# A change to a kernel

A Trainium2 kernel in Tile. Each change is traced through the code before it is run; then its result is given, and at the end why.

## The inputs

From the reference program:

~~~python
D_MODEL = 4096
BATCH = 1
SEQ = 256
DEPTH = 1
D_MIX = D_MODEL
D_ATTN = D_MIX // 2
HEAD_DIM = 128
N_HEADS = D_ATTN // HEAD_DIM
D_POOL = D_MIX - D_ATTN
POOL_SIZES = (2, 4, 8, 16)
N_POOL_GROUPS = len(POOL_SIZES)
POOL_GROUP_DIM = D_POOL // N_POOL_GROUPS
DILATED_PATTERNS = ((128, 1), (512, 4), (2048, 16))
Q_BLOCK = 128
EPS = 1e-6
kernel_name = "hybrid_dilated_attn_pool_adaln_block"
_drawn_inputs = setup_inputs
def setup_inputs(seed: int = 0) -> dict:
    key = jax.random.key(seed)
    ks = jax.random.split(key, 12)
    f32 = jnp.float32
    x = jax.random.normal(ks[0], (BATCH, SEQ, D_MODEL), f32)
    c = jax.random.normal(ks[1], (BATCH, D_MODEL), f32)
    norm_gain = 1.0 + 0.05 * jax.random.normal(ks[2], (DEPTH, D_MODEL), f32)
    w_ada = jax.random.normal(ks[3], (DEPTH, D_MODEL, 3 * D_MODEL), f32) * D_MODEL ** -0.5
    b_ada = 0.02 * jax.random.normal(ks[4], (DEPTH, 3 * D_MODEL), f32)
    n_in = 4 * D_ATTN + 2 * D_POOL
    w_in = jax.random.normal(ks[5], (DEPTH, D_MODEL, n_in), f32) * D_MODEL ** -0.5
    w_pool = jax.random.normal(ks[6], (DEPTH, N_POOL_GROUPS, POOL_GROUP_DIM, POOL_GROUP_DIM), f32) * POOL_GROUP_DIM ** -0.5
    pool_scale = 0.5 + 0.1 * jax.random.normal(ks[7], (DEPTH, D_POOL), f32)
    w_out = jax.random.normal(ks[8], (DEPTH, D_MIX, D_MODEL), f32) * D_MIX ** -0.5
    final_gain = 1.0 + 0.05 * jax.random.normal(ks[9], (D_MODEL,), f32)
    return {"x": x, "c": c, "norm_gain": norm_gain, "w_ada": w_ada, "b_ada": b_ada,
            "w_in": w_in, "w_pool": w_pool, "pool_scale": pool_scale,
            "w_out": w_out, "final_gain": final_gain}
def setup_inputs(seed=0):
    import zlib
    import numpy as np
    out = dict(_drawn_inputs(seed))
    spreads = {}
    factors = {'b_ada': 3.492}
    for name, (base, spread) in spreads.items():
        noise = np.random.default_rng([zlib.crc32(name.encode()), seed]).standard_normal(out[name].shape)
        drawn = base * np.exp(spread * noise) if base else spread * noise
        out[name] = __import__('jax').numpy.asarray(drawn.astype(out[name].dtype))
    for name, factor in factors.items():
        out[name] = (out[name] * factor).astype(out[name].dtype)
    return out
~~~

## The kernel

This version passes the check below.

~~~python
from contextlib import ExitStack
import concourse.bass as bass
import concourse.tile as tile
from concourse import mybir
from concourse._compat import with_exitstack
F32 = mybir.dt.float32
F32R = mybir.dt.float32r
AF = mybir.ActivationFunctionType
ALU = mybir.AluOpType
AX = mybir.AxisListType
P = 128
S = 256
NT = S // P
D = 4096
KT = D // P
CH = 512
N_HEADS = 16
HG = 4
NHG = N_HEADS // HG
E = 128
EPS = 1e-6
POOL_SIZES = (2, 4, 8, 16)
PATTERNS = ((128, 1), (512, 4), (2048, 16))
UNITS = (2,) * 16
NU = len(UNITS)
US = [sum(UNITS[:i]) for i in range(NU + 1)]
HB = 2
A0 = 1
WIN = 5
LAG = 2
RATES = (0.8, 0.8, 0.8, 0.5, 0.46, 0.5, 0.5, 0.5, 0.48, 0.5, 0.5, 0.54)
DEPTH = 3
HOLD = 1
EARLY = 4
XSTEP = 0.2
NFLIP = 6
GATE1 = 0.65
GATE2 = 0.79
PIECE = 2
HELD = 6
SPARE = 0
RAWB = 7
WHB = 3
WLB = 3
PSB = 2
PSMB = 4
LINE = 512
RAW = PIECE * CH
ADA_COST = 0.728 * PIECE
@with_exitstack
def tile_hybrid_block(
    ctx: ExitStack,
    tc: tile.TileContext,
    x: bass.AP,
    c: bass.AP,
    norm_gain: bass.AP,
    w_ada: bass.AP,
    b_ada: bass.AP,
    w_in: bass.AP,
    w_pool: bass.AP,
    pool_scale: bass.AP,
    w_out: bass.AP,
    final_gain: bass.AP,
    k_ident: bass.AP,
    k_att: bass.AP,
    k_band: bass.AP,
    out: bass.AP,
):
    nc = tc.nc
    PSUM = bass.MemoryType.PSUM
    const = ctx.enter_context(tc.tile_pool(name="const", bufs=1))
    accp = ctx.enter_context(tc.tile_pool(name="accp", bufs=1))
    strm = ctx.enter_context(tc.tile_pool(name="strm", bufs=2))
    def slot_a(shape, dtype=F32):
        return accp.tile(shape, dtype, name="sa", bufs=16, align_bytes=LINE)
    def slot_b(shape, dtype=F32):
        return accp.tile(shape, dtype, name="sb", bufs=8, align_bytes=LINE)
    ps = ctx.enter_context(tc.tile_pool(name="ps", bufs=PSB, space=PSUM))
    ps_m = ctx.enter_context(tc.tile_pool(name="ps_m", bufs=PSMB, space=PSUM))
    def misc():
        return ps_m.tile([P, CH], F32, name="psm")
    def raw_tile():
        return strm.tile([P, RAW], F32, name="raw", bufs=RAWB)
    x_v = x.rearrange("b (t p) d -> p (b t) d", p=P)
    out_v = out.rearrange("b (t p) d -> p (b t) d", p=P)
    wa_v = w_ada[0].rearrange("(k p) (three d) -> p k three d", p=P, three=3)
    wi_v = w_in[0].rearrange("(k p) n -> p k n", p=P)
    wo_v = w_out[0].rearrange("(k p) n -> p k n", p=P)
    ident = const.tile([P, P], F32, name="ident")
    colA = const.tile([P, P], F32, name="colA")
    colB = const.tile([P, 2 * KT], F32, name="colB")
    ones_m = const.tile([P, P], F32, name="ones_m")
    rows_b = ones_m
    cact = const.tile([P, KT], F32, name="cact")
    ones = const.tile([P, 1], F32, name="ones")
    gb = const.tile([P, KT], F32, name="gb")
    ssq = const.tile([P, NT, 8], F32, name="ssq")
    rr = const.tile([P, NT], F32, name="rr")
    h_cm = ExitStack()
    ada_cm = ExitStack()
    x_cm = ExitStack()
    hp = h_cm.enter_context(tc.tile_pool(name="hp", bufs=WIN, side="right"))
    adap = ada_cm.enter_context(tc.tile_pool(name="ada", bufs=2, side="right"))
    xp = x_cm.enter_context(tc.tile_pool(name="xp", bufs=1))
    xT = xp.tile([P, KT, S], F32, name="xT")
    rows = xp.tile([P, P], F32, name="rows")
    diag_r = xp.tile([P, NT, P], F32, name="diag_r")
    NR = 3 * KT + 16
    nc.sync.dma_start(out=rows[0:KT], in_=c.rearrange("b (k p) -> (b k) p", p=P))
    nc.sync.dma_start(out=ident, in_=k_ident)
    nc.vector.memset(ones, 1.0)
    pt = misc()
    nc.tensor.transpose(out=pt[:, 0:KT], in_=rows[0:KT], identity=ident[0:KT, 0:KT])
    nc.scalar.activation(out=cact, in_=pt[:, 0:KT], func=AF.Silu)
    gainc = colA[:, KT:2 * KT]
    psc = colA[:, 3 * KT:NR]
    def load_columns():
        nc.sync.dma_start(out=rows[KT:2 * KT], in_=norm_gain.rearrange("b (k p) -> (b k) p", p=P))
        nc.sync.dma_start(out=rows[3 * KT:NR], in_=pool_scale.rearrange("b (k p) -> (b k) p", p=P))
        nc.sync.dma_start(out=rows_b[0:2 * KT], in_=b_ada.rearrange("b (k p) -> (b k) p", p=P)[0:2 * KT])
        nc.vector.memset(rows[2 * KT:3 * KT], 0.0)
        pt = misc()
        nc.tensor.transpose(out=pt[:, 0:NR], in_=rows[0:NR], identity=ident[0:NR, 0:NR])
        nc.scalar.copy(out=colA[:, 0:NR], in_=pt[:, 0:NR])
        pt = misc()
        nc.tensor.transpose(out=pt[:, 0:2 * KT], in_=rows_b[0:2 * KT], identity=ident[0:2 * KT, 0:2 * KT])
        nc.vector.tensor_copy(colB, pt[:, 0:2 * KT])
        nc.vector.memset(ones_m, 1.0)
        nc.vector.scalar_tensor_tensor(out=gb, in0=colB[:, KT:2 * KT], scalar=1.0, in1=gainc,
                                       op0=ALU.add, op1=ALU.mult)
    def rms_scale(ss, dst):
        nc.vector.tensor_reduce(out=dst, in_=ss, axis=AX.X, op=ALU.add)
        nc.vector.tensor_scalar(out=dst, in0=dst, scalar1=1.0 / D, scalar2=EPS,
                                op0=ALU.mult, op1=ALU.add)
        nc.scalar.activation(out=dst, in_=dst, func=AF.Sqrt)
        nc.vector.reciprocal(out=dst, in_=dst)
    def ada_acc(acc, rt, kts, width, init=None):
        for i, kt in enumerate(kts):
            r = rt[:, i * width:(i + 1) * width]
            if kt == 0 and init is None:
                nc.vector.tensor_scalar(out=acc, in0=r, scalar1=cact[:, 0:1], scalar2=None, op0=ALU.mult)
            else:
                nc.vector.scalar_tensor_tensor(out=acc, in0=r, scalar=cact[:, kt:kt + 1],
                                               in1=init if kt == 0 else acc,
                                               op0=ALU.mult, op1=ALU.add)
    delayed = []
    def late_work(f, lag=None):
        delayed.append(f)
        while len(delayed) > (HOLD if lag is None else lag):
            delayed.pop(0)()
    def flush_work():
        while delayed:
            delayed.pop(0)()
    def ada_tasks(u, pool):
        w = 2 * UNITS[u] * P
        n = RAW // w
        cs = slice(US[u] * P, US[u + 1] * P)
        acc = []
        tasks = []
        for a in range(0, KT, n):
            kts = list(range(a, min(KT, a + n)))
            def f(kts=kts):
                if not acc:
                    acc.append(pool.tile([P, 2 * HB * P], F32, name="aacc")[:, 0:w])
                rt = raw_tile()
                m = len(kts)
                v = rt[:, 0:m * w].rearrange("p (n s d) -> p n s d", n=m, s=2)
                if m == 1:
                    nc.sync.dma_start(out=v[:, 0], in_=wa_v[:, kts[0], 0:2, cs])
                else:
                    for i in range(2):
                        nc.sync.dma_start(out=v[:, :, i], in_=wa_v[:, kts[0]:kts[-1] + 1, i, cs])
                late_work(lambda: ada_acc(acc[0], rt, kts, w))
            tasks.append(f)
        return acc, tasks
    hs = {}
    htile = {}
    def build_h(u, acc, pool, xT):
        flush_work()
        uk, k0 = UNITS[u], US[u]
        pc = misc()
        for j in range(2 * uk):
            nc.tensor.matmul(pc[:, j:j + 1], lhsT=acc[:, j * P:(j + 1) * P], rhs=ones, start=True, stop=True)
        s12 = const.tile([P, 2, HB], F32, name="s12", bufs=2)
        ks = slice(k0, k0 + uk)
        nc.vector.tensor_tensor(out=s12[:, 0, 0:uk], in0=pc[:, 0:uk], in1=colB[:, ks], op=ALU.add)
        nc.vector.tensor_tensor(out=s12[:, 1, 0:uk], in0=pc[:, uk:2 * uk], in1=gainc[:, ks], op=ALU.mult)
        nc.vector.tensor_tensor(out=s12[:, 1, 0:uk], in0=s12[:, 1, 0:uk], in1=gb[:, ks], op=ALU.add)
        for a in range(0, uk, 2):
            kk = k0 + a
            if kk % HB == 0:
                htile[kk // HB] = [pool.tile([P, HB, S], F32R, name=n, align_bytes=LINE) for n in ("hh", "hl")]
            hh, hl = [v[:, kk % HB:kk % HB + 2] for v in htile[kk // HB]]
            hf = strm.tile([P, 2, S], F32, name="hf")
            for i in range(2):
                nc.scalar.activation(out=hf[:, i], in_=xT[:, kk + i], func=AF.Identity,
                                     scale=s12[:, 1, a + i:a + i + 1], bias=s12[:, 0, a + i:a + i + 1])
            nc.scalar.copy(out=hh, in_=hf)
            nc.vector.tensor_tensor(out=hl, in0=hf, in1=hh.bitcast(F32), op=ALU.subtract)
            for i in range(2):
                hs[kk + i] = (hh[:, i], hl[:, i])
    count = [0]
    def split_piece(src, n, spare=False):
        rt = raw_tile()
        v = rt.rearrange("p (k n) -> p k n", n=CH)
        nc.sync.dma_start(out=v[:, 0:n], in_=src)
        if spare:
            wh, wl = [slot_a([P, PIECE, CH], F32R) for _ in range(2)]
        else:
            wh = strm.tile([P, PIECE, CH], F32R, name="wh", bufs=WHB, align_bytes=LINE)
            wl = strm.tile([P, PIECE, CH], F32R, name="wl", bufs=WLB, align_bytes=LINE)
        nc.scalar.copy(out=wh[:, 0:n], in_=v[:, 0:n])
        eng = nc.gpsimd if count[0] % 4 == 3 else nc.vector
        count[0] += 1
        eng.tensor_tensor(out=wl[:, 0:n], in0=v[:, 0:n], in1=wh[:, 0:n].bitcast(F32), op=ALU.subtract)
        return wh, wl
    def products(pt, hv, wh, wl, first, last):
        n = len(hv)
        seq = [(t, i, p, wh) for i in range(n) for t in range(NT) for p in range(2)]
        seq += [(t, i, 0, wl) for t in range(NT) for i in range(n)]
        for e, (t, i, p, w) in enumerate(seq):
            started = first and not any(q[0] == t for q in seq[:e])
            ended = last and not any(q[0] == t for q in seq[e + 1:])
            nc.tensor.matmul(pt[t], lhsT=hv[i][p][:, t * P:(t + 1) * P], rhs=w[:, i], start=started, stop=ended)
    chains = []
    pending = []
    hooks = []
    def tick(n):
        for f in hooks:
            f(n)
        for ch in list(chains):
            ch.pop(0)()
            if not ch:
                chains.remove(ch)
        if pending and len(chains) < DEPTH and not (chains and pending[0][0] == "alone"):
            ch = pending.pop(0)
            if ch[0] == "alone":
                ch.pop(0)
            ch.pop(0)()
            if ch:
                chains.append(ch)
    order = []
    for i in range(NHG):
        order += [i, 4 + i, 8 + i, 12 + i]
    for g in range(len(POOL_SIZES)):
        order += [16 + g, 20 + g]
    accs = {}
    def visit(ch, ka, kb):
        pt = ps.tile([P, NT, CH], F32, name="mm")
        npc = -(-(kb - ka) // PIECE)
        szs = [(kb - ka) // npc + (1 if i < (kb - ka) % npc else 0) for i in range(npc)]
        k = ka
        for n in szs:
            wh, wl = split_piece(wi_v[:, k:k + n, ch * CH:(ch + 1) * CH], n)
            hv = [hs[k + i] for i in range(n)]
            products([pt[:, t] for t in range(NT)], hv, wh, wl, k == ka, k + n == kb)
            k += n
            tick(n)
        if ka == 0:
            accs[ch] = (slot_b if 8 <= ch < 16 else slot_a)([P, NT, CH])
            nc.scalar.copy(out=accs[ch], in_=pt)
        else:
            nc.vector.tensor_tensor(out=accs[ch], in0=pt, in1=accs[ch], op=ALU.add)
    def merge(a, b):
        done = 0
        for i, f in enumerate(a):
            f()
            want = min(len(b), len(b) * (i + 1) // len(a))
            while done < want:
                b[done]()
                done += 1
    NCH = len(order)
    done = [0] * NCH
    used = [0] * NCH
    first = [ada_tasks(u, adap) for u in range(A0)]
    todo = [f for _, t in first for f in t]
    xs = []
    todo.insert(EARLY, load_columns)
    def load_x(q):
        xs.append(slot_b([P, NT, CH]))
        nc.sync.dma_start(out=xs[q], in_=x_v[:, :, q * CH:(q + 1) * CH])
        for t in range(NT):
            junk = strm.tile([P, 2, S], F32, name="hf").rearrange("p a s -> p (a s)")
            nc.scalar.activation(out=junk, in_=xs[q][:, t], func=AF.Square, accum_out=ssq[:, t, q:q + 1])
    def r_ready():
        rms_scale(ssq, rr)
        for t in range(NT):
            nc.vector.tensor_scalar(out=diag_r[:, t], in0=ident, scalar1=rr[:, t:t + 1], scalar2=None,
                                    op0=ALU.mult)
    def flip_x(q):
        for a in range(2):
            px = misc()
            for i in range(2):
                for t in range(NT):
                    nc.tensor.matmul(px[:, i * S + t * P:i * S + (t + 1) * P],
                                     lhsT=xs[q][:, t, (2 * a + i) * P:(2 * a + i + 1) * P], rhs=diag_r[:, t],
                                     start=True, stop=True)
            dst = xT[:, q * 4 + 2 * a:q * 4 + 2 * a + 2].rearrange("p k t -> p (k t)")
            nc.scalar.copy(out=dst, in_=px)
    nx = 0
    for i, f in enumerate(todo):
        f()
        while i >= EARLY and nx < 8 and (nx + 1) * XSTEP <= (i - EARLY + 1):
            load_x(nx)
            nx += 1
            if nx == 8:
                r_ready()
                for q in range(NFLIP):
                    flip_x(q)
    for u in range(A0):
        build_h(u, first[u][0][0], hp, xT)
    for q in range(NFLIP, 8):
        flip_x(q)
    state = {"ready": A0, "built": A0, "cur": ada_tasks(A0, adap), "credit": 0.0, "age": 0}
    def ada_hook(n):
        st = state
        st["credit"] += n * RATES[min(st["built"], len(RATES) - 1)]
        st["age"] += 1
        while st["cur"] and st["cur"][1] and st["credit"] > 0:
            if len(st["cur"][1]) == 1 and min(used) < ((US[st["built"] + 1] - 1) // HB - WIN + 1) * HB:
                st["credit"] = 0.0
                break
            st["cur"][1].pop(0)()
            st["credit"] -= ADA_COST
        if st["cur"] and not st["cur"][1]:
            u = st["built"]
            build_h(u, st["cur"][0][0], hp, xT)
            st["built"] += 1
            st["age"] = 0
            st["cur"] = ada_tasks(u + 1, adap) if u + 1 < NU else None
        if st["age"] >= LAG:
            st["ready"] = st["built"]
    hooks.append(ada_hook)
    ptr = 0
    while state["ready"] < NU:
        c = ptr % NCH
        ptr += 1
        ka, kb = done[c], US[state["ready"]]
        if ka < kb:
            done[c] = kb
            visit(order[c], ka, kb)
            used[c] = kb
        else:
            ada_hook(1.0)
    hooks.remove(ada_hook)
    x_cm.close()
    ada_cm.close()
    late = ctx.enter_context(tc.tile_pool(name="late", bufs=1, reuse_waits="tile"))
    def wide_tile(dtype):
        return late.tile([P, HG, S], dtype, name="tq", bufs=3, align_bytes=LINE)
    attc = late.tile([P, 2, 3 * P], F32, name="attc")
    band = late.tile([P, 4, 2 * P + 16], F32, name="band")
    nc.sync.dma_start(out=attc, in_=k_att)
    nc.sync.dma_start(out=band, in_=k_band)
    yh = [None] * 8
    yl = [None] * 8
    qT = {}
    ydone = [0] * 8
    def transposed(ch, scale):
        stages = []
        for hf in range(HG // 2):
            def f(hf=hf):
                if hf == 0:
                    qT[ch] = wide_tile(F32)
                pt = misc()
                for j in range(2):
                    hd = hf * 2 + j
                    for t in range(NT):
                        nc.tensor.transpose(out=pt[:, j * S + t * P:j * S + (t + 1) * P],
                                            in_=accs[ch][:, t, hd * E:(hd + 1) * E], identity=ident)
                nc.scalar.mul(out=qT[ch][:, 2 * hf:2 * hf + 2], in_=pt, mul=scale)
            stages.append(f)
        return stages
    def gating(i):
        sg = accs[12 + i]
        nc.scalar.activation(out=sg, in_=sg, func=AF.Silu)
        yh[i] = slot_a([P, HG, S], F32R)
        yl[i] = slot_a([P, HG, S], F32R)
    def head(i, j):
        v = accs[8 + i]
        sg = accs[12 + i]
        hd = i * HG + j
        hsl = slice(j * E, (j + 1) * E)
        slope = 2.0 ** (-8.0 * (hd + 1) / N_HEADS)
        k = {}
        def scores():
            qt, kt = qT[i], qT[4 + i]
            pt = misc()
            nc.tensor.matmul(pt[:, 0:P], lhsT=qt[:, j, 0:P], rhs=kt[:, j, 0:P], start=True, stop=True)
            nc.tensor.matmul(pt[:, P:3 * P], lhsT=qt[:, j, P:S], rhs=kt[:, j], start=True, stop=True)
            tt = late.tile([P, 3 * P], F32, name="sm", bufs=5)
            nc.vector.scalar_tensor_tensor(out=tt, in0=attc[:, 0], scalar=slope, in1=pt[:, 0:3 * P],
                                           op0=ALU.mult, op1=ALU.subtract)
            st = k["st"] = late.tile([P, 3, 2], F32, name="st", bufs=5)
            pr = k["pr"] = late.tile([P, 3 * P], F32, name="sm", bufs=5)
            for t, sl in ((0, slice(0, P)), (1, slice(P, 3 * P))):
                nc.vector.tensor_reduce(out=st[:, 0, t:t + 1], in_=tt[:, sl], axis=AX.X, op=ALU.min)
                nc.scalar.activation(out=pr[:, sl], in_=tt[:, sl], func=AF.Exp, scale=-1.0, bias=st[:, 0, t:t + 1])
            for t, sl in ((0, slice(0, P)), (1, slice(P, 3 * P))):
                nc.vector.scalar_tensor_tensor(out=pr[:, sl], in0=pr[:, sl], scalar=1.0, in1=attc[:, 1, sl],
                                               op0=ALU.mult, op1=ALU.mult, accum_out=st[:, 1, t:t + 1])
            nc.vector.reciprocal(out=st[:, 2], in_=st[:, 1])
        def flip():
            pt = misc()
            for b in range(3):
                nc.tensor.transpose(out=pt[:, b * P:(b + 1) * P], in_=k["pr"][:, b * P:(b + 1) * P], identity=ident)
            k["prT"] = late.tile([P, 3 * P], F32, name="sm", bufs=5)
            nc.scalar.copy(out=k["prT"], in_=pt[:, 0:3 * P])
        def mix():
            po = misc()
            prT = k["prT"]
            nc.tensor.matmul(po[:, 0:P], lhsT=prT[:, 0:P], rhs=v[:, 0, hsl], start=True, stop=True)
            nc.tensor.matmul(po[:, P:2 * P], lhsT=prT[:, P:2 * P], rhs=v[:, 0, hsl], start=True, stop=False)
            nc.tensor.matmul(po[:, P:2 * P], lhsT=prT[:, 2 * P:3 * P], rhs=v[:, 1, hsl], start=False, stop=True)
            y = k["y"] = late.tile([P, S], F32, name="y", bufs=2).rearrange("p (t e) -> p t e", e=E)
            for t in range(NT):
                nc.vector.scalar_tensor_tensor(out=y[:, t], in0=po[:, t * P:(t + 1) * P],
                                               scalar=k["st"][:, 2, t:t + 1], in1=sg[:, t, hsl],
                                               op0=ALU.mult, op1=ALU.mult)
        def store():
            pt = misc()
            for t in range(NT):
                nc.tensor.transpose(out=pt[:, t * P:(t + 1) * P], in_=k["y"][:, t], identity=ident)
            nc.scalar.copy(out=yh[i][:, j], in_=pt[:, 0:S])
            nc.vector.tensor_tensor(out=yl[i][:, j], in0=pt[:, 0:S], in1=yh[i][:, j].bitcast(F32), op=ALU.subtract)
            ydone[i] += 1
        return [scores, flip, mix, store]
    def pool_mix(g):
        u, gp = accs[16 + g], accs[20 + g]
        k = {}
        stages = []
        def gate_t(a):
            if a == 0:
                k["sg"] = wide_tile(F32)
            pt = misc()
            for j in range(2):
                cs = slice((2 * a + j) * P, (2 * a + j + 1) * P)
                for t in range(NT):
                    nc.tensor.transpose(out=pt[:, j * S + t * P:j * S + (t + 1) * P], in_=gp[:, t, cs], identity=ident)
            nc.scalar.activation(out=k["sg"][:, 2 * a:2 * a + 2], in_=pt, func=AF.Silu)
        def band_t(a):
            if a == 0:
                k["ph"] = wide_tile(F32R)
                k["pl"] = wide_tile(F32R)
            pt = misc()
            for j in range(2):
                cs = slice((2 * a + j) * P, (2 * a + j + 1) * P)
                o = j * S
                nc.tensor.matmul(pt[:, o:o + P], lhsT=u[:, 0, cs], rhs=band[:, g, 0:P], start=True, stop=True)
                nc.tensor.matmul(pt[:, o + P:o + S], lhsT=u[:, 1, cs], rhs=band[:, g, P:S], start=True, stop=False)
                nc.tensor.matmul(pt[:, o + P:o + P + 16], lhsT=u[:, 0, cs], rhs=band[:, g, S:S + 16],
                                 start=False, stop=True)
            c2 = slice(2 * a, 2 * a + 2)
            nc.scalar.copy(out=k["ph"][:, c2], in_=pt)
            nc.vector.tensor_tensor(out=k["pl"][:, c2], in0=pt.rearrange("p (c s) -> p c s", s=S),
                                    in1=k["ph"][:, c2].bitcast(F32), op=ALU.subtract)
        def lin():
            yh[4 + g] = slot_a([P, HG, S], F32R)
            yl[4 + g] = slot_a([P, HG, S], F32R)
            po = [misc(), misc()]
            wv = w_pool[0, g].rearrange("(k p) n -> p k n", p=P)
            w = [split_piece(wv[:, 2 * a:2 * a + 2], 2) for a in range(2)]
            for d in range(4):
                o = po[d // 2][:, (d % 2) * S:(d % 2 + 1) * S]
                ds = slice(d * P, (d + 1) * P)
                for c_ in range(4):
                    wh, wl = w[c_ // 2][0][:, c_ % 2, ds], w[c_ // 2][1][:, c_ % 2, ds]
                    ph, pl = k["ph"][:, c_], k["pl"][:, c_]
                    nc.tensor.matmul(o, lhsT=wh, rhs=ph, start=(c_ == 0), stop=False)
                    nc.tensor.matmul(o, lhsT=wh, rhs=pl, start=False, stop=False)
                    nc.tensor.matmul(o, lhsT=wl, rhs=ph, start=False, stop=(c_ == 3))
            for d in range(4):
                y = late.tile([P, S], F32, name="y", bufs=2)
                nc.vector.scalar_tensor_tensor(out=y, in0=po[d // 2][:, (d % 2) * S:(d % 2 + 1) * S],
                                               scalar=psc[:, g * 4 + d:g * 4 + d + 1],
                                               in1=k["sg"][:, d], op0=ALU.mult, op1=ALU.mult)
                nc.scalar.copy(out=yh[4 + g][:, d], in_=y)
                nc.vector.tensor_tensor(out=yl[4 + g][:, d], in0=y, in1=yh[4 + g][:, d].bitcast(F32), op=ALU.subtract)
                ydone[4 + g] += 1
        def both(f, g_, a):
            f(a)
            g_(a)
        return ["alone", lambda: both(band_t, gate_t, 0), lambda: both(band_t, gate_t, 1), lin]
    gates = {}
    bz = late.tile([P, CH], F32, name="bz")
    nc.gpsimd.memset(bz, 0.0)
    bg_v = b_ada[:, 2 * D:3 * D]
    def gate_tasks(sl, gpool):
        acc = []
        tasks = []
        for a in range(0, KT, PIECE):
            kts = list(range(a, min(KT, a + PIECE)))
            def f(kts=kts):
                if not acc:
                    acc.append(gpool.tile([P, CH], F32, name="gacc", bufs=1))
                    nc.sync.dma_start(out=bz[0:1], in_=bg_v[:, sl * CH:(sl + 1) * CH])
                rt = raw_tile()
                n = len(kts)
                v = rt[:, 0:n * CH].rearrange("p (k n) -> p k n", n=CH)
                nc.sync.dma_start(out=v, in_=wa_v[:, kts[0]:kts[0] + n, 2, sl * CH:(sl + 1) * CH])
                late_work(lambda: ada_acc(acc[0], rt, kts, CH, bz))
            tasks.append(f)
        def fin():
            flush_work()
            pg = misc()
            nc.tensor.matmul(pg, lhsT=ones_m, rhs=acc[0], start=True, stop=True)
            gates[sl] = late.tile([P, CH], F32, name="gt", bufs=6)
            nc.scalar.copy(out=gates[sl], in_=pg)
        tasks.append(fin)
        return tasks
    gate_q = []
    for sl in range(8):
        gate_q += gate_tasks(sl, strm)
    GPS = len(gate_q) // 8
    gst = {"rate": GATE1, "credit": 0.0}
    def gate_hook(n):
        gst["credit"] += gst["rate"] * n / PIECE
        while gate_q and gst["credit"] > 0:
            gate_q.pop(0)()
            gst["credit"] -= 1.0
    hooks.append(gate_hook)
    for c, ch in enumerate(order):
        visit(ch, done[c], KT)
        if ch < 4:
            pending.append(transposed(ch, 1.0 / E ** 0.5))
        elif ch < 8:
            pending.append(transposed(ch, 1.0))
        elif 12 <= ch < 16:
            i = ch - 12
            gating(i)
            pending.extend(head(i, j) for j in range(HG))
        elif ch >= 20:
            pending.append(pool_mix(ch - 20))
    h_cm.close()
    gst["rate"] = GATE2
    fin = ctx.enter_context(tc.tile_pool(name="fin", bufs=1, side="right", reuse_waits="tile"))
    xn = []
    ss2 = const.tile([P, NT, 8], F32, name="ss2")
    r2 = const.tile([P, NT], F32, name="r2")
    fg_v = final_gain.rearrange("(a n) -> a n", a=1)
    def need_gate(n):
        while len(gate_q) > GPS * (7 - n):
            gate_q.pop(0)()
    def prods_of_tile(pt, t, pieces, last):
        seq = []
        for hv, wh, wl in pieces:
            seq += [(hv[i][p], w[:, i]) for i in range(len(hv)) for p, w in ((0, wh), (1, wh), (0, wl))]
        for e, (h, w) in enumerate(seq):
            nc.tensor.matmul(pt[t], lhsT=h[:, t * P:(t + 1) * P], rhs=w, start=False,
                             stop=last and e == len(seq) - 1)
    def finish(t, fg):
        dst = r2[:, t:t + 1]
        rms_scale(ss2[:, t], dst)
        for n in range(8):
            v = xn[n][:, t]
            if n == 7:
                nc.vector.scalar_tensor_tensor(out=v, in0=v, scalar=dst, in1=fg, op0=ALU.mult, op1=ALU.mult)
            elif n % 2 == 0:
                nc.vector.tensor_scalar(out=v, in0=v, scalar1=dst, scalar2=None, op0=ALU.mult)
            else:
                nc.scalar.mul(out=v, in_=v, mul=dst)
            nc.sync.dma_start(out=out_v[:, t, n * CH:(n + 1) * CH], in_=v)
    def out_chunk(n):
        cs = slice(n * CH, (n + 1) * CH)
        if n < 7:
            pw = ps.tile([P, NT, CH], F32, name="mm")
            pt = [pw[:, t] for t in range(NT)]
        else:
            pt = [misc() for t in range(NT)]
        xn.append(slot_b([P, NT, CH]))
        nc.sync.dma_start(out=xn[n], in_=x_v[:, :, cs])
        fg = fin.tile([P, CH], F32, name="fg")
        nc.sync.dma_start(out=fg, in_=fg_v[:, cs].to_broadcast([P, CH]))
        k = 0
        held = []
        while k < KT:
            m = min(PIECE, KT - k)
            if k + 2 * PIECE >= KT > k + PIECE:
                need_gate(n)
            wh, wl = split_piece(wo_v[:, k:k + m, cs], m, n == 7 and KT - HELD * PIECE <= k < KT - SPARE * PIECE)
            while not all(ydone[kk // HG] == HG for kk in range(k, k + m)):
                tick(0)
            yv = [(yh[kk // 4][:, kk % 4], yl[kk // 4][:, kk % 4]) for kk in range(k, k + m)]
            if n == 7 and k + m > KT - HELD * PIECE:
                held.append((yv, wh, wl))
                prods_of_tile(pt, 0, held[-1:], k + m == KT)
            else:
                products(pt, yv, wh, wl, k == 0, k + m == KT)
            k += m
            tick(m)
        xc = xn[n]
        gt = gates[n]
        y = fin.tile([P, NT, CH], F32, name="yo")
        def close(tp):
            w = [P, tp.stop - tp.start, CH]
            src = pw if n < 7 else pt[tp.start].unsqueeze(1)
            nc.vector.tensor_tensor(out=y[:, tp], in0=src, in1=gt.unsqueeze(1).to_broadcast(w), op=ALU.mult)
            nc.vector.tensor_tensor(out=xc[:, tp], in0=y[:, tp], in1=xc[:, tp], op=ALU.add)
            for t in range(tp.start, tp.stop):
                nc.scalar.activation(out=y[:, t], in_=xc[:, t], func=AF.Square, accum_out=ss2[:, t, n:n + 1])
        if n < 7:
            close(slice(0, NT))
            nc.vector.tensor_tensor(out=xc, in0=xc, in1=fg.unsqueeze(1).to_broadcast([P, NT, CH]), op=ALU.mult)
        else:
            nc.scalar.activation(out=r2, in_=ss2[:, :, 6], func=AF.Sqrt)
            for t in range(NT):
                if t > 0:
                    prods_of_tile(pt, t, held, True)
                close(slice(t, t + 1))
                finish(t, fg)
    for n in range(8):
        out_chunk(n)
_INS = ['x', 'c', 'norm_gain', 'w_ada', 'b_ada', 'w_in', 'w_pool', 'pool_scale', 'w_out', 'final_gain']
_OUTS = [((1, 256, 4096), 'float32')]
def shape_constants():
    import numpy as np
    ident = np.eye(P, dtype=np.float32)
    t = np.arange(S)[:, None]
    s = np.arange(S)[None, :]
    cnt = np.zeros((S, S), np.float32)
    for window, dil in PATTERNS:
        cnt += ((t >= s) & (t - s <= window) & ((t - s) % dil == 0)).astype(np.float32)
    dist = np.where(cnt > 0, (t - s).astype(np.float32), np.float32(1e30))
    att = np.zeros((P, 2, 3 * P), np.float32)
    for i, m in enumerate((dist, cnt)):
        att[:, i, 0:P] = m[0:P, 0:P]
        att[:, i, P:] = m[P:, :]
    band = np.zeros((P, len(POOL_SIZES), 2 * P + 16), np.float32)
    for g, w in enumerate(POOL_SIZES):
        ti, to = np.arange(S)[:, None], np.arange(S)[None, :]
        m = ((ti <= to) & (ti > to - w)) / np.minimum(to + 1, w) - (ti == to)
        band[:, g, 0:P] = m[0:P, 0:P]
        band[:, g, P:S] = m[P:, P:]
        band[:, g, S:] = m[0:P, P:P + 16]
    return {"ident": ident, "att": att, "band": band}
def kernel(**inputs):
    import numpy as _np
    import concourse.bacc as _bacc
    import concourse.tile as _tile
    from concourse import mybir as _mybir
    from concourse.bass_utils import run_bass_kernel_spmd as _run
    nc = _bacc.Bacc("TRN2", target_bir_lowering=False, num_devices=1, dynamic_dma_scratch_size=1024)
    arrays, args = {}, []
    for name in _INS:
        a = _np.ascontiguousarray(inputs[name])
        arrays[f"in_{name}_dram"] = a
        args.append(nc.dram_tensor(f"in_{name}_dram", a.shape, _mybir.dt.from_np(a.dtype), kind="ExternalInput").ap())
    for name, a in shape_constants().items():
        arrays[f"in_const_{name}_dram"] = a
        args.append(nc.dram_tensor(f"in_const_{name}_dram", a.shape, _mybir.dt.from_np(a.dtype), kind="ExternalInput").ap())
    for i, (shape, dtype) in enumerate(_OUTS):
        dt = _mybir.dt.from_np(_np.dtype(dtype))
        args.append(nc.dram_tensor(f"out_{i}_dram", shape, dt, kind="ExternalOutput").ap())
    with _tile.TileContext(nc) as tc:
        tile_hybrid_block(tc, *args)
    r = _run(nc, [arrays], core_ids=[0])
    got = tuple(r.results[0][f"out_{i}_dram"] for i in range(len(_OUTS)))
    return got[0]
~~~

## The check

Each version is built for the chip and then run in the instruction-level simulator with its race detector on. The run must end, and the outputs must be finite and agree with the reference within bounds. A version can fail by a data race, a semaphore race, a deadlock, NaN or inf, wrong values, a read of memory that it has not written, or a refusal by the build. The simulator fills memory that was never written with NaN and refuses most reads of bytes that still belong to an earlier tile. Tile gives a tile its slot at its first write; tiles of one tag take their slots in the order in which the code first writes them, while other ready work may be reordered; a deadlock over slots is found when the kernel is built.

## Change 1, to the kernel above

~~~diff
--- before.py
+++ after.py
@@ -43,7 +43,7 @@
 WHB = 3
 WLB = 3
 PSB = 2
-PSMB = 4
+PSMB = 2
 LINE = 512
 RAW = PIECE * CH
 ADA_COST = 0.728 * PIECE
@@ -77,6 +77,7 @@
         return accp.tile(shape, dtype, name="sb", bufs=8, align_bytes=LINE)
     ps = ctx.enter_context(tc.tile_pool(name="ps", bufs=PSB, space=PSUM))
     ps_m = ctx.enter_context(tc.tile_pool(name="ps_m", bufs=PSMB, space=PSUM))
+    ps_a = ctx.enter_context(tc.tile_pool(name="ps_a", bufs=2, space=PSUM))
     def misc():
         return ps_m.tile([P, CH], F32, name="psm")
     def raw_tile():
@@ -161,7 +162,7 @@
             kts = list(range(a, min(KT, a + n)))
             def f(kts=kts):
                 if not acc:
-                    acc.append(pool.tile([P, 2 * HB * P], F32, name="aacc")[:, 0:w])
+                    acc.append(ps_a.tile([P, 2 * HB * P], F32, name="aacc")[:, 0:w])
                 rt = raw_tile()
                 m = len(kts)
                 v = rt[:, 0:m * w].rearrange("p (n s d) -> p n s d", n=m, s=2)
@@ -178,6 +179,9 @@
     def build_h(u, acc, pool, xT):
         flush_work()
         uk, k0 = UNITS[u], US[u]
+        psum_acc = acc
+        acc = adap.tile([P, 2 * HB * P], F32, name="aflat")
+        nc.scalar.copy(out=acc, in_=psum_acc)
         pc = misc()
         for j in range(2 * uk):
             nc.tensor.matmul(pc[:, j:j + 1], lhsT=acc[:, j * P:(j + 1) * P], rhs=ones, start=True, stop=True)
@@ -492,7 +496,7 @@
             kts = list(range(a, min(KT, a + PIECE)))
             def f(kts=kts):
                 if not acc:
-                    acc.append(gpool.tile([P, CH], F32, name="gacc", bufs=1))
+                    acc.append(ps_a.tile([P, 2 * HB * P], F32, name="aacc"))
                     nc.sync.dma_start(out=bz[0:1], in_=bg_v[:, sl * CH:(sl + 1) * CH])
                 rt = raw_tile()
                 n = len(kts)
@@ -502,8 +506,10 @@
             tasks.append(f)
         def fin():
             flush_work()
+            flat = gpool.tile([P, CH], F32, name="gacc", bufs=1)
+            nc.scalar.copy(out=flat, in_=acc[0])
             pg = misc()
-            nc.tensor.matmul(pg, lhsT=ones_m, rhs=acc[0], start=True, stop=True)
+            nc.tensor.matmul(pg, lhsT=ones_m, rhs=flat, start=True, stop=True)
             gates[sl] = late.tile([P, CH], F32, name="gt", bufs=6)
             nc.scalar.copy(out=gates[sl], in_=pg)
         tasks.append(fin)
~~~

### Trace

1. Hunks in order.
 - `PSMB` goes from 4 to 2: tag `psm` in pool `ps_m`, one bank per slot.
 - New PSUM pool `ps_a`, `bufs=2`.
 - In `ada_tasks`, tag `aacc` moves from SBUF pool `adap` to `ps_a`, shape [128, 512] fp32.
 - In `build_h`, a new SBUF tile `aflat` from `adap` receives `nc.scalar.copy(out=acc, in_=psum_acc)`, and the column matmuls read it.
 - In `gate_tasks`, the accumulator moves from `gacc` in `strm` to tag `aacc` in `ps_a`.
 - In `fin`, a new tile `flat` (tag `gacc`, one buffer) receives a ScalarE copy of the accumulator, and the `pg` matmul reads it.

2. PSUM space. `mm` is [128, 2, 512] fp32, 4 KiB, 2 banks, times 2 = 4 banks. `psm` takes 2 banks. `aacc` is 512 × 4 = 2 KiB, one bank, times 2 = 2. The sum is 8, and the Trainium skill's PSUM page gives 8 banks per partition. It fits exactly.

3. SBUF space. `adap` loses two 2 KiB `aacc` slots and gains two 2 KiB `aflat` slots. `gacc` keeps its one 2 KiB slot in `strm`. There is no growth.

4. Are the new operands legal? `ada_acc` on VectorE writes fp32 to `acc` in PSUM, with `in0=r` in SBUF, `in1=acc` in PSUM and the scalar in SBUF. The PSUM page permits one PSUM tensor input and 4-byte writes. For gates, `in1=init` is `bz` in SBUF for kt 0. The matmul operands `lhsT=acc` and `rhs=flat` are in SBUF after the copies. No GpSimd instruction or DMA touches `aacc`: the DMA beside the gate allocation goes to `bz`. All legal.

5. Are the bytes written before the read? In `ada_tasks`, w = 2·2·128 = 512, so the slice spans the whole tile, and kt 0 writes all 512 columns with `tensor_scalar`. `flush_work()` stands ahead of the copy in both `build_h` and `fin`, so all 16 accumulation tasks are issued first. `adap` is read by `build_h` as the enclosing name; it is opened before the first call and closed after the last unit. This closes.

6. `aacc` slots. Unit u is accumulated, copied by `build_h`, and only then does unit u+1 write. The gates follow the same pattern: `fin` of slice sl flushes before slice sl+1 begins, because `gate_q` is popped in order. Each accumulator is released by a copy that needs only an SBUF tile. One live at a time is enough, so two slots suffice.

7. `psm` with two slots, ordinary users. `transposed`, `scores`, `flip`, `mix`, `store`, `band_t`, `gate_t`, `flip_x`, `build_h` and `load_columns` each write one tile and read it out in the same stage. `lin` holds `po = [misc(), misc()]`, two slots, but its reads depend on `k["ph"]`, `k["pl"]`, `k["sg"]`, weights and `psc`; none needs a later `psm` tile. No cycle there.

8. The long-lived user is the last chunk: `pt = [misc() for t in range(NT)]` for n = 7. At k = 0 the test `n == 7 and k + m > KT - HELD * PIECE` is 2 > 20, false, so `products` writes both pt[0] and pt[1]. Both `psm` slots are therefore taken from k = 0. They are released by `close(slice(t, t + 1))`, after the k loop, which also reads `gt = gates[n]`, that is gates[7].

9. Does gates[7] need another `psm` tile after k = 0? `fin` does `pg = misc()` and then `nc.scalar.copy(out=gates[sl], in_=pg)`. The question is whether slice 7's `fin` is popped before chunk 7 begins. `gate_q` has 8 × (16 + 1) = 136 tasks, GPS = 17.

10. Pops before chunk 7, first the k-tiles left after the phase of `ada_hook`. Each unit needs 16 tasks × 1.456 = 23.3 credit. Divided by `RATES`: built 1 and 2 take 29.1 each, 3 takes 46.6, 4 takes 50.6, 5 to 7 take 46.6 each, 8 takes 48.5, 9 and 10 take 46.6 each, 11 to 15 take 43.1 each. The sum is about 653 k-tiles, and `LAG` adds about 4. Supply is 48 k-tiles per ready unit, ahead of consumption at each stage (29 of 48, 58 of 96, 105 of 144, 155 of 192), so idle calls are few. The hold on `min(used)` asks for a lag of four units while the lag at a unit's last task is at most three, so it does not bind. Of 24 × 32 = 768 k-tiles, about 111 remain for the visits with `gate_hook`.

11. Those give 111 × 0.65 / 2 ≈ 36 pops. Chunks 0 to 6 give 7 × 16 × 0.79 ≈ 88.5. The total is about 125 of 136 when chunk 7 starts. `need_gate(6)` demands only 7 × 17 = 119 done, and the natural count at that point is about 123, so it forces nothing more. `tick(0)` adds no credit. About ten tasks, slice 7's `fin` last among them, remain. Emptying the queue earlier would need roughly 30 more k-tiles in the visits, well outside the error of the estimate.

12. Within chunk 7, the hook adds 0.79 per piece, so by k = 28 about 11 more are popped, which covers the rest including `fin`. So slice 7's `pg` is first written after pt[0] and pt[1].

13. Slot trace. psm slot A: pt[0]; slot B: pt[1]; next in tag order: pg. The pg matmul waits for release of pt[0] or pt[1]. pt[0]'s release needs the `close(slice(0, 1))` multiply, whose `in1=gt` needs gates[7], which needs pg. pt[1]'s release needs its own close, with the same gates[7]. The cycle is closed and no reordering breaks it, since tiles of one tag are first written in code order. With four slots, pg had a third bank.

14. Remaining places. The gate accumulator in chunk 7 lives in `ps_a` and does not help pg. All heads and pool stages are finished in chunk 0 by the `ydone` loop, so no other `psm` user enters chunk 7. `flat` has one buffer, released by the pg matmul; it is waited on by nothing else after slice 7.

15. Weighing. Space, operand legality and write-before-read all close. The one fault is the slot cycle among pt[0], pt[1] and slice 7's pg over two `psm` slots. It holds on every schedule and is met when the kernel is built. The forecast is a deadlock.

Verdict before the run: it deadlocks (chance of passing: 4 in 100).

### Result

The version deadlocked.

~~~text
DeadlockException: Deadlock detected!
Tile psm_13082 (needed by I-13083, InstMatmult from kernel.py::512) is waiting for a slot of tag 'psm' (without tag= or offset=, a tile's tag is its name) of pool 'ps_m' (bufs=2); all of that tag's slots are held by psm_12832, psm_12833.
If the tiles on a line above must be live at the same time, raise bufs= for their tag or give some of them another tag.
  line 660, in kernel: with _tile.TileContext(nc) as tc:
~~~

## Trying a fix

Step 13 found this fault. psm_12832 and psm_12833 are chunk 7's pt[0] and pt[1]; psm_13082 is slice 7's pg, written by I-13083, with bufs=2 from `PSMB = 2`. The pg tile needs a bank outside `psm`; `aacc` has an idle second slot.

~~~diff
--- before.py
+++ after.py
@@ -509,5 +509,5 @@
             flat = gpool.tile([P, CH], F32, name="gacc", bufs=1)
             nc.scalar.copy(out=flat, in_=acc[0])
-            pg = misc()
+            pg = ps_a.tile([P, 2 * HB * P], F32, name="aacc")
             nc.tensor.matmul(pg, lhsT=ones_m, rhs=flat, start=True, stop=True)
             gates[sl] = late.tile([P, CH], F32, name="gt", bufs=6)
~~~

Tag `aacc` now alternates accumulator and pg. The accumulator is released by the copy to `flat`, pg by the copy to `gates[sl]`, so neither waits for chunk 7's close. PSUM stays at 4 + 2 + 2 = 8 banks. A pg could hold its slot while `gt` has no free buffer, but only about two slices finish before chunk 0, against six buffers. The untested VectorE accumulation in PSUM remains the smaller risk. Chance of passing: 88 in 100.

The patched version passed the check.

The run bears out step 13: with pg in `aacc`, the build finds no deadlock and the outputs pass; the version was not run on a chip. The patch cures the fault, and the accumulators stay in PSUM. The gates give up the spare accumulator slot: where `pg` has the other slot, the next slice's accumulator reuses its predecessor's slot and waits for the copy to `flat`. "are chunk 7's pt[0] and pt[1]" is read from the code; the message gives those holders no lines. That the waiting `pg` is slice 7's is read from the code too.

## Why change 1 failed

The rule comes from the message: a tile waits until a slot of its own tag is free. Where the held tiles fill every slot of the tag and the release of each waits for one value, that value must therefore not need a tile of that tag that is first written after them. Before the change, `PSMB = 4` left slots for `pg` beside the last chunk's pair; the same `pt` and `pg` lines stood there unharmed.

On a chip. The build stops while the instructions are being ordered, so no program exists and nothing reaches a chip.

The trace in hindsight. The forecast was right. Step 13 decided it, on the long-lived pair found in step 8 and the ordering in steps 9 to 12. Step 7 is loose in one count: `flip_x` and `load_columns` each write two `psm` tiles in a call, not one, but each is read out before the next is taken, so its conclusion stands.

Steps 10 and 11 rest on an estimate of the credit schedule; recounted, its totals hold. The result settles that doubt: a `psm` tile for the `pg` matmul was asked for while both slots were held. The trace named no second fault, and the patched version showed none.

To carry over. When a change lowers the slot count of a shared tag, find the tiles still held when later tiles of that tag are first written, and check whether releasing them needs a value whose own tile of that tag is first written later. Count the slots at that moment, not only the eight banks.
